# One transformer layer: GLA, HGRN and latent-attention mixers, then gated feed-forward

A Trainium2 kernel in Tile, and a series of changes to it. Each change is traced through the code, then its result is given.

The kernel first multiplies the scaled input by projection weights, each fp32 operand being split into a float32r high part and a low remainder so that mm3 forms three matmuls per product. Weight chunks stream from nc.sync through three-slot rings, ScalarE makes the high part, and VectorE, in places with GpSimd, makes the low part. Mixer outputs pass through an output projection, and bridge interleaves that with normalisation, transposes and the feed-forward products, using item lists with work placed before (pre_) or after (post) each item. Matmul results sit in four acc and four aux PSUM slots, and general tiles come from 62 u slots and a smaller m tag. The scheduler derives semaphore waits from the reads and writes in traced order and gives each tile its slot at its first write.

## The inputs

The reference program's inputs, by name, type and shape:

~~~text
x: float32 [1, 512, 2048]
positions: int32 [1, 512]
attn_pre_norm: float32 [1, 2048]
w_in: float32 [1, 2048, 4688]
gla_gate_w2: float32 [1, 16, 256]
gla_gate_b: float32 [1, 256]
gla_out_norm: float32 [1, 128]
hgrn_lb_logits: float32 [1, 512]
hgrn_out_norm: float32 [1, 128]
mla_q_norm: float32 [1, 512]
mla_wq_b: float32 [1, 512, 1536]
mla_kv_norm: float32 [1, 512]
mla_wkv_b: float32 [1, 512, 2048]
mla_out_norm: float32 [1, 1024]
w_out: float32 [1, 2048, 2048]
attn_post_norm: float32 [1, 2048]
ffn_pre_norm: float32 [1, 2048]
w_gate: float32 [1, 2048, 5632]
w_up: float32 [1, 2048, 5632]
w_down: float32 [1, 5632, 2048]
ffn_post_norm: float32 [1, 2048]
~~~

## The kernel

This version passes the check below. Parts that the changes do not touch are left out, as marked.

~~~python
from contextlib import ExitStack
import numpy as np
import concourse.bass as bass
import concourse.tile as tile
from concourse import mybir
F32 = mybir.dt.float32
F32R = mybir.dt.float32r
I32 = mybir.dt.int32
U8 = mybir.dt.uint8
AF = mybir.ActivationFunctionType
ALU = mybir.AluOpType
PSUM = bass.MemoryType.PSUM
P = 128
S = 512
D = 2048
KT = D // P
DFF = 5632
FT = DFF // P
EPS = 1e-6
NTT = S // P
NU = 62
NMIX = 15
NEXT = 22
NR = 3
NHU = 30
NEA = 8
NPRE = 26
NUNIT = FT
NLAST = 6
NWARM = 0
LEVELS = (64, 32, 16, 8, 4, 2, 1)
O_GQ, O_GK, O_GV, O_GLOW, O_GOUT = 0, 256, 512, 1024, 1040
O_HQ, O_HF, O_HI, O_HOUT = 1552, 2064, 2576, 3088
O_QC, O_KVC, O_KPE = 3600, 4112, 4624
C_PRE, C_POST, C_FFN = 0, 16, 32
C_MQ, C_MKV, C_MO = 48, 52, 56
C_GO, C_HO, C_LB, C_GB = 64, 65, 66, 70
C_INVF, C_SGN = 72, 73
NCC = 74
TWO_PI = 2.0 * np.pi
M23 = float(1.5 * 2 ** 23)
M34 = float(1.5 * 2 ** 34)
def _bits12(v):
    m, e = np.frexp(v)
    return float(np.ldexp(np.floor(m * 4096.0), e - 12))
CW1 = _bits12(TWO_PI)
CW2 = _bits12(TWO_PI - CW1)
CW3 = float(np.float32(TWO_PI - CW1 - CW2))
class Net:
    def __init__(self, tc, t, out):
        self.tc = tc
        self.nc = tc.nc
        self.t = t
        self.out = out
        self.uid = 0
    def nm(self, s):
        self.uid += 1
        return f"{s}{self.uid}"
    def u(self, dt=F32):
        return self.U.tile([P, 512], dt, tag="u", name=self.nm("u"))
    def mx(self, dt=F32):
        return self.M.tile([P, 512], dt, tag="m", name=self.nm("m"))
    def sm(self, n=4, dt=F32):
        return self.C.tile([P, 8], dt, tag="small", name=self.nm("sm"), bufs=20)[:, :n]
    def acc(self):
        return self.PA.tile([P, 512], F32, tag="acc", name=self.nm("acc"))
    def aux(self):
        return self.PX.tile([P, 512], F32, tag="aux", name=self.nm("aux"))
    def hp(self, off=40000):
        return self.tc.high_priority(off)
    def wload(self, src, n=1024):
        st = self.R.tile([P, 1024], F32, tag="ws", name=self.nm("ws"), bufs=NR)[:, :n]
        self.nc.sync.dma_start(st, src)
        return st
    def whi(self, st, n=1024):
        h = self.R.tile([P, 1024], F32R, tag="wh", name=self.nm("wh"), bufs=NR)[:, :n]
        self.nc.scalar.activation(h, st, AF.Copy)
        return h
    def wlo(self, st, h, n=1024, pool=0):
        nc = self.nc
        lo = self.R.tile([P, 1024], F32R, tag="wl", name=self.nm("wl"), bufs=NR)[:, :n]
        d = n - pool
        nc.vector.tensor_tensor(lo[:, :d], st[:, :d], h[:, :d], op=ALU.subtract)
        if pool:
            nc.gpsimd.tensor_tensor(lo[:, d:], st[:, d:], h[:, d:], op=ALU.subtract)
        return lo
    def wsplit(self, src, n=1024):
        with self.hp():
            st = self.wload(src, n)
            h = self.whi(st, n)
            return h, self.wlo(st, h, n)
    def mm3(self, ps, ah, al, bh, bl, start, stop):
        mm = self.nc.tensor.matmul
        mm(ps, lhsT=ah, rhs=bh, start=start, stop=False)
        mm(ps, lhsT=ah, rhs=bl, start=False, stop=False)
        mm(ps, lhsT=al, rhs=bh, start=False, stop=stop)
    def split(self, src, hi=None, lo=None, alloc=None):
        alloc = alloc or self.u
        hi = alloc(F32R) if hi is None else hi
        lo = alloc(F32R) if lo is None else lo
        self.nc.scalar.activation(hi, src, AF.Copy)
        self.nc.vector.tensor_tensor(lo, src, hi, op=ALU.subtract)
        return hi, lo
    def gemm_fm(self, w, blk, xs, evac, ps=None):
        nk = len(xs)
        ps = ps or [self.acc(), self.acc()]
        for kc in range(nk // 4):
            wh, wl = self.wsplit(w[blk, kc])
            for k4 in range(4):
                k = kc * 4 + k4
                xh, xl = xs[k]
                for c in range(2):
                    sl = slice(k4 * 256 + c * P, k4 * 256 + (c + 1) * P)
                    self.mm3(ps[c], wh[:, sl], wl[:, sl], xh, xl, k == 0, k == nk - 1)
        with self.hp():
            for c in range(2):
                evac(c, ps[c])
    def gemm_tm(self, w, blk, xs, evac):
        nk = len(xs)
        ps = [self.acc() for _ in range(NTT)]
        for kc in range(nk // 2):
            wh, wl = self.wsplit(w[blk, kc])
            for k2 in range(2):
                k = kc * 2 + k2
                xh, xl = xs[k]
                ws = slice(k2 * 512, (k2 + 1) * 512)
                for tt in range(NTT):
                    ts = slice(tt * P, (tt + 1) * P)
                    self.mm3(ps[tt], xh[:, ts], xl[:, ts], wh[:, ws], wl[:, ws],
                             k == 0, k == nk - 1)
        with self.hp():
            for tt in range(NTT):
                evac(tt, ps[tt])
    def rstd(self, ss, n, cols, eng=None):
        nc = self.nc
        eng = eng or nc.vector
        v = self.sm(cols)
        nc.vector.tensor_scalar(v, ss, 1.0 / n, EPS, op0=ALU.mult, op1=ALU.add)
        ii = self.sm(cols, I32)
        nc.vector.tensor_scalar(ii, v.bitcast(I32), 1, None, op0=ALU.logical_shift_right)
        y = self.sm(cols)
        nc.vector.tensor_scalar(y.bitcast(I32), ii, -1.0, 1597463007.0,
                                op0=ALU.mult, op1=ALU.add)
        w = self.sm(cols)
        eng.tensor_scalar(v, v, -0.5, None, op0=ALU.mult)
        for _ in range(3):
            eng.tensor_tensor(w, y, y, op=ALU.mult)
            eng.tensor_tensor(w, w, v, op=ALU.mult)
            if eng is nc.vector:
                eng.scalar_tensor_tensor(y, w, 1.5, y, op0=ALU.add, op1=ALU.mult)
            else:
                eng.tensor_scalar(w, w, 1.5, None, op0=ALU.add)
                eng.tensor_tensor(y, y, w, op=ALU.mult)
        return y
    def colsum(self, sqs, ps=None):
        ps = self.aux()[:, :NTT] if ps is None else ps
        for tt in range(NTT):
            for i, sq in enumerate(sqs):
                self.nc.tensor.matmul(ps[:, tt:tt + 1], lhsT=sq[:, tt * P:(tt + 1) * P],
                                      rhs=self.one, start=i == 0, stop=i == len(sqs) - 1)
        return ps
    def bcast(self, r):
        ps = self.aux()
        for tt in range(NTT):
            self.nc.tensor.matmul(ps[:, tt * P:(tt + 1) * P],
                                  lhsT=r[:, tt:tt + 1].broadcast_to([P, P]),
                                  rhs=self.ident, start=True, stop=True)
        return ps
    def colrms(self, sqs, n):
        return self.rstd(self.colsum(sqs), n, NTT)
    def run(self, ctx):
        tc, nc, t = self.tc, self.nc, self.t
        E = ctx.enter_context
        self.C = E(tc.tile_pool(name="cst", bufs=1))
        self.R = E(tc.tile_pool(name="ring", bufs=1))
        self.U = E(tc.tile_pool(name="uni", bufs=NU))
        self.PA = E(tc.tile_pool(name="pacc", bufs=4, space=PSUM))
        self.PX = E(tc.tile_pool(name="paux", bufs=4, space=PSUM))
        nc.scalar.preload_act_table_set("natural_log_exp_and_others")
        self.consts()
        with tc.tile_pool(name="mix", bufs=NMIX) as self.M:
            c = lambda shape, dt, name: self.M.tile(shape, dt, name=name, bufs=1)
            self.rmask = c([P, 512], F32, "rmask")
            self.causal = c([P, 640], F32, "causal")
            self.w2 = c([P, 256], F32, "w2")
            self.rbx = c([P, 512], F32, "rbx")
            self.kph = c([P, 512], F32R, "kph")
            self.kpl = c([P, 512], F32R, "kpl")
            self.mixer()
        with tc.tile_pool(name="ec", bufs=1, reuse_waits="tile") as self.EC:
            self.wout()
        with tc.tile_pool(name="ext", bufs=NEXT, reuse_waits="tile") as self.M:
            self.down()
    def consts(self):
        nc, t = self.nc, self.t
        c = lambda shape, dt, name: self.C.tile(shape, dt, name=name)
        self.col = c([P, NCC], F32, "col")
        nc.scalar.dma_start(self.col, t["cols"])
        self.ident = c([P, P], F32, "ident")
        nc.scalar.dma_start(self.ident, t["ident"])
        self.one = c([P, 1], F32, "one")
        nc.gpsimd.memset(self.one, 1.0)
        self.lmask = c([P, 7 * 64], U8, "lmask")
    def g(self, i):
        return self.col[:, i:i + 1]
    def load_xk(self, k):
        nc, t = self.nc, self.t
        with self.hp():
            st = self.mx()
            nc.sync.dma_start(st, t["xT"][k])
            xh, xl = self.u(F32R), self.u(F32R)
            nc.scalar.activation(xh, st, AF.Copy, scale=self.g(C_PRE + k))
            nc.vector.scalar_tensor_tensor(xl, st, self.g(C_PRE + k), xh,
                                           op0=ALU.mult, op1=ALU.subtract)
            self.x.append((xh, xl))
        if k == 0:
            self.xss = st
            nc.scalar.activation(st, st, AF.Square)
        else:
            nc.scalar.activation(st, st, AF.Square)
            (nc.vector if k % 2 else nc.gpsimd).tensor_tensor(self.xss, self.xss, st, op=ALU.add)
    def first_blocks(self, w, evac):
        nc, t = self.nc, self.t
        self.x = []
        wz = self.mx(F32R)
        nc.vector.memset(wz.bitcast(F32), 0.0)
        wp = self.aux()
        for i in range(NWARM):
            nc.tensor.matmul(wp, lhsT=wz[:, :P], rhs=wz, start=True, stop=True)
        ps = [[self.acc(), self.acc()] for _ in range(2)]
        for kc in range(KT // 4):
            for b in range(2):
                if kc == 0 and b == 0:
                    self.load_xk(0)
                wh, wl = self.wsplit(w[b, kc])
                if kc == 0 and b == 0:
                    for k in range(1, 4):
                        self.load_xk(k)
                if b == 1 and kc < 3:
                    for k in range(kc * 4 + 4, kc * 4 + 8):
                        self.load_xk(k)
                for k4 in range(4):
                    k = kc * 4 + k4
                    xh, xl = self.x[k]
                    for c in range(2):
                        sl = slice(k4 * 256 + c * P, k4 * 256 + (c + 1) * P)
                        self.mm3(ps[b][c], wh[:, sl], wl[:, sl], xh, xl, k == 0, k == KT - 1)
        self.rx = self.C.tile([P, NTT], F32, name="rx")
        with self.hp():
            nc.vector.tensor_copy(self.rx, self.colrms([self.xss], D))
            nc.scalar.copy(self.rbx, self.bcast(self.rx))
        for b in range(2):
            for c in range(2):
                evac(c, ps[b][c])
        lm = self.mx(I32)[:, :7 * 64]
        nc.scalar.dma_start(lm, t["lmask"])
        nc.vector.tensor_copy(self.lmask, lm)
        nc.scalar.dma_start(self.rmask, t["rmask"])
        nc.scalar.dma_start(self.causal, t["causal"])
        nc.scalar.dma_start(self.w2[64:80, :], t["w2"])
    def mixer(self):
        nc, t = self.nc, self.t
        wf, wt = t["wf"], t["wt"]
        def scaled(dst, fn=None, mul=None):
            def ev(c, ps):
                o = self.u()
                dst.append(o)
                if mul is None:
                    nc.vector.tensor_tensor(o, ps, self.rbx, op=ALU.mult)
                else:
                    nc.vector.scalar_tensor_tensor(o, ps, mul, self.rbx,
                                                   op0=ALU.mult, op1=ALU.mult)
                if fn is not None:
                    nc.scalar.activation(o, o, fn)
            return ev
        def tokmaj(dst, fn=AF.Copy):
            def ev(tt, ps):
                o = self.u()
                dst.append(o)
                nc.scalar.activation(o, ps, fn, scale=self.rx[:, tt:tt + 1])
            return ev
        hf, hq, hi, gk, gq, gv, qc, kvc = ([] for _ in range(8))
        self.first_blocks(wf, scaled(hf))
        for b in range(2, 4):
            self.gemm_fm(wf, b, self.x, scaled(hq, AF.Silu))
        self.gemm_tm(wt, 0, self.x, tokmaj(hi))
        self.prep_lb()
        y = [None] * 16
        done = []
        def hgrn(h):
            k, b = self.hgrn_prep(h, hf[h])
            yield
            yield from self.gla_group(hq[h], k, b, 1.0, [(hi, h, 0, P, 4 + h)], done)
        def gla(p):
            b = self.gla_prep(p, kpe)
            yield
            yield from self.gla_group(gq[p], gk[p], b, 1.0 / 16.0,
                                      [(gv, 2 * p, 0, 64, 2 * p),
                                       (gv, 2 * p + 1, 64, 128, 2 * p + 1)], done)
        def weave(*gens):
            gens = list(gens)
            while gens:
                for g in list(gens):
                    if next(g, 0) == 0:
                        gens.remove(g)
# ... lines 306 to 332 left out
        def finish():
            for idx, o, r in done:
                sg = gates[2 + idx // 4]
                hs = slice(idx % 4 * P, (idx % 4 + 1) * P)
                for c in range(NTT):
                    cs = slice(c * P, (c + 1) * P)
                    nc.vector.scalar_tensor_tensor(o[:, cs], o[:, cs], r[:, c:c + 1],
                                                   sg[c][:, hs], op0=ALU.mult, op1=ALU.mult)
                y[idx] = o
# ... lines 342 to 348 left out
    def prep_lb(self):
        nc = self.nc
        lg = self.col[:, C_LB:C_LB + 4]
        c = lambda n: self.C.tile([P, 4], F32, name=n)
        e, lb, self.lba, self.lbc, self.lbn = c("lbe"), c("lbv"), c("lba"), c("lbc"), c("lbn")
        nc.vector.tensor_tensor(e, lg, lg, op=ALU.subtract)
        nc.scalar.activation(e, e, AF.Exp)
        nc.vector.reciprocal(lb, e)
        nc.vector.tensor_tensor(e, e, lb, op=ALU.mult)
        nc.vector.tensor_tensor(lb, e, e, op=ALU.subtract)
        nc.vector.tensor_scalar(self.lba, lb, 1e-18, None, op0=ALU.max)
        nc.scalar.activation(self.lba, self.lba, AF.Ln)
# ... lines 361 to 363 left out
        nc.vector.tensor_scalar(self.lbn, self.lba, -1.0, None, op0=ALU.mult)
    def softlog(self, src, bias=0.0):
        nc = self.nc
        l = self.mx()
        nc.scalar.activation(l, src, AF.Abs, bias=bias)
        nc.scalar.activation(l, l, AF.Exp, scale=-1.0)
        nc.scalar.activation(l, l, AF.Ln, bias=1.0)
        return l
    def scan(self, lg):
        b = self.mx()
        self.nc.vector.tensor_tensor_scan(b, self.rmask, lg, 0.0, op0=ALU.mult, op1=ALU.add)
        return b
    def hgrn_prep(self, h, x):
        nc = self.nc
        l = self.softlog(x)
        nc.vector.scalar_tensor_tensor(x, x, 0.0, l, op0=ALU.min, op1=ALU.subtract)
        nc.vector.tensor_scalar(x, x, self.lbc[:, h:h + 1], None, op0=ALU.add)
        l2 = self.softlog(x, self.lbn[:, h:h + 1])
        nc.vector.scalar_tensor_tensor(l, x, self.lba[:, h:h + 1], l2, op0=ALU.max, op1=ALU.add)
        b = self.scan(l)
        nc.scalar.activation(x, l, AF.Exp)
        nc.vector.tensor_scalar(x, x, -1.0, 1.0, op0=ALU.mult, op1=ALU.add)
        return x, b
    def low80(self):
        nc, t = self.nc, self.t
        ps = self.acc()
        for kc in range(2):
            wh, wl = self.wsplit(t["w80"][kc], 640)
            for k8 in range(8):
                k = kc * 8 + k8
                sl = slice(k8 * 80, (k8 + 1) * 80)
                self.mm3(ps[:80, :], wh[:, sl], wl[:, sl], *self.x[k], k == 0, k == KT - 1)
        o = self.u()
        with self.hp():
            nc.vector.tensor_tensor(o[:80], ps[:80], self.rbx[:80], op=ALU.mult)
        return o
    def gla_prep(self, p, low):
        nc = self.nc
        ps = self.aux()
        nc.tensor.matmul(ps, lhsT=self.w2[64:80, p * P:(p + 1) * P], rhs=low[64:80, :],
                         start=True, stop=True)
        z = self.mx()
        nc.scalar.activation(z, ps, AF.Identity, bias=self.g(C_GB + p))
        l = self.softlog(z)
        nc.vector.scalar_tensor_tensor(z, z, 0.0, l, op0=ALU.min, op1=ALU.subtract)
        return self.scan(z)
    def gla_group(self, q, k, b, esc, heads, done):
# ... lines 411 to 413 left out
        A = []
        for (_, _, p0, p1, _) in heads:
# ... lines 416 to 420 left out
            nc.vector.tensor_tensor(
                a.rearrange("p (c i) -> p c i", c=NTT), ps.rearrange("p (c i) -> p c i", c=NTT),
                self.ident.rearrange("p (o i) -> p o i", o=1).broadcast_to([P, NTT, P]),
                op=ALU.mult)
            A.append(a)
        pair = nh == 2
        kts = [self.mx(), self.mx()]
        for li, s in enumerate(LEVELS):
# ... lines 429 to 463 left out
            else:
                qt = self.M.tile([P, 256], F32, tag="qt", name=self.nm("qt"), bufs=4)
# ... lines 466 to 532 left out
    def rope_tables(self):
# ... lines 534 to 536 left out
        V = nc.vector
# ... lines 538 to 554 left out
    def rope(self, x, p1, y):
        nc = self.nc
        xs = self.mx()
        for b in range(0, p1, 64):
            nc.scalar.copy(xs[b:b + 32], x[b + 32:b + 64])
            nc.scalar.copy(xs[b + 32:b + 64], x[b:b + 32])
        nc.gpsimd.tensor_tensor(xs[:p1], xs[:p1], self.sinT[:p1], op=ALU.mult)
        nc.vector.tensor_tensor(y[:p1], x[:p1], self.cosT[:p1], op=ALU.mult)
        nc.vector.tensor_tensor(y[:p1], y[:p1], xs[:p1], op=ALU.add)
    def rope_k(self, low):
        nc = self.nc
        y = self.mx()
        self.rope(low, 64, y)
        nc.scalar.copy(y[64:128], y[0:64])
        self.split(y, self.kph, self.kpl)
# ... lines 570 to 582 left out
    def mla(self, qn, kvn, y):
# ... lines 584 to 592 left out
                def ev_v(tt, ps):
                    o = self.u()
                    nc.scalar.copy(o, ps)
                    v.append(o)
# ... lines 597 to 650 left out
        def transp(s, nk):
            pt = self.aux()
            for c in range(0, nk, P):
                nc.tensor.transpose(pt[:, c:c + P], s[:, c:c + P], self.ident)
            pT = self.mx()
            nc.scalar.copy(pT[:, :nk], pt[:, :nk])
            return pT
# ... lines 658 to 684 left out
        NUN = 8 * NTT
# ... lines 686 to 699 left out
    def wout_chunk(self, y, b, kc, ps, ts=slice(0, S)):
        wh, wl = self.wsplit(self.t["wo"][b, kc])
        for k4 in range(4):
            k = kc * 4 + k4
            yh, yl = y[k]
            for c in range(2):
                sl = slice(k4 * 256 + c * P, k4 * 256 + (c + 1) * P)
                self.mm3(ps[c][:, ts], wh[:, sl], wl[:, sl], yh[:, ts], yl[:, ts],
                         k % 8 == 0, k % 8 == 7)
# ... lines 709 to 725 left out
    def wout(self):
# ... lines 727 to 729 left out
        with ExitStack() as ea:
            self.M = ea.enter_context(tc.tile_pool(name="ea", bufs=NEA, reuse_waits="tile"))
# ... lines 732 to 742 left out
    def ev(self):
        return self.EC.tile([P, 256], F32, tag="ev", name=self.nm("ev"), bufs=5)
    def gv(self):
        return self.EC.tile([P, 512], F32, tag="g", name=self.nm("g"), bufs=4)
    def bridge(self, q01, ea):
        tc, nc, t, y = self.tc, self.nc, self.t, self.y
        H = (slice(0, 256), slice(256, 512))
        tt_ = nc.vector.tensor_tensor
        x2d, hd, pcd = t["x2d"], t["hd"], t["pcd"]
        ss = self.C.tile([P, 16], F32, name="ss2")
# ... lines 753 to 755 left out
        hq = lambda: self.M.tile([P, 256], F32, tag="hq", name=self.nm("hq"), bufs=12)
        rm = [self.EC.tile([P, 256], F32, name=f"rm{i}") for i in range(2)]
        r2 = [self.EC.tile([P, 256], F32, name=f"r2{i}") for i in range(2)]
        def at(d, i, f, *args):
            d.setdefault(i, []).append((f, args))
        def ocolsum():
            rs["o"] = self.colsum([self.ssum])
        def orstd():
            rs["o"] = self.rstd(rs["o"], 1024, NTT)
        def obcast():
            rs["o"] = self.bcast(rs["o"])
        def ocopy():
            self.rbm = self.u()
            nc.scalar.copy(self.rbm, rs["o"])
        def ofix(k):
            m, q = self.ms[k], q01[k // 2][k % 2]
            nc.gpsimd.tensor_tensor(q, q, self.rbm, op=ALU.mult)
            nc.gpsimd.tensor_tensor(m, m, q, op=ALU.add)
            sq = mss if k == 0 else q
            nc.scalar.activation(sq, m, AF.Square)
            if k:
                nc.gpsimd.tensor_tensor(mss, mss, sq, op=ALU.add)
        def wout_mm(b, kc, hf):
            def f(wh, wl):
                if kc % 2 == 0:
                    al = self.aux if kc else self.acc
                    ps[b, hf, kc // 2] = al()[:, :256], al()[:, :256]
                p = ps[b, hf, kc // 2]
                for k4 in range(4):
                    k = kc * 4 + k4
                    yh, yl = y[k]
                    for c in range(2):
                        sl = slice(k4 * 256 + c * P, k4 * 256 + (c + 1) * P)
                        self.mm3(p[c], wh[:, sl], wl[:, sl], yh[:, H[hf]], yl[:, H[hf]],
                                 k % 8 == 0, k % 8 == 7)
            return f
        def evac(b, hf):
            if hf == 0:
                self.ms += [self.u(), self.u()]
            m = [self.ms[2 * b + c][:, H[hf]] for c in range(2)]
            for c in range(2):
                tt_(m[c], ps[b, hf, 1][c], self.rbm[:, H[hf]], op=ALU.mult)
            for c in range(2):
                tt_(m[c], m[c], ps[b, hf, 0][c], op=ALU.add)
            sqs[b, hf] = []
            for c in range(2):
                sq = hq()
                nc.scalar.activation(sq, self.ms[2 * b + c][:, H[hf]], AF.Square)
                if b < 7:
                    nc.gpsimd.tensor_tensor(mss[:, H[hf]], mss[:, H[hf]], sq, op=ALU.add)
                sqs[b, hf].append(sq)
        def colsum(hf):
            p = self.aux()
            for i in range(2):
                tt = 2 * hf + i
                ws = [mss[:, tt * P:(tt + 1) * P]]
                ws += [q[:, i * P:(i + 1) * P] for q in sqs[7, hf]]
                for j, wq in enumerate(ws):
                    nc.tensor.matmul(p[:, i:i + 1], lhsT=wq, rhs=self.one,
                                     start=j == 0, stop=j == len(ws) - 1)
            rs[hf] = p[:, :2]
        def rstd(hf):
            rs[hf] = self.rstd(rs[hf], D, 2)
        def bcast(hf):
            p = self.aux()
            for i in range(2):
                nc.tensor.matmul(p[:, i * P:(i + 1) * P],
                                 lhsT=rs[hf][:, i:i + 1].broadcast_to([P, P]),
                                 rhs=self.ident, start=True, stop=True)
            rs[hf] = p[:, :256]
        def rcopy(dst, hf):
            nc.scalar.copy(dst[hf], rs[hf])
        xr = {}
        def xload(hf, k):
            xr[k] = hq()
            nc.sync.dma_start(xr[k], t["xT"][k][:, H[hf]])
        def xk(hf, k):
            m, x = self.ms[k][:, H[hf]], xr.pop(k)
            nc.vector.scalar_tensor_tensor(m, m, self.g(C_POST + k), rm[hf],
                                           op0=ALU.mult, op1=ALU.mult)
            nc.gpsimd.tensor_tensor(m, x, m, op=ALU.add)
        trp = {}
        def tr(kq, tt):
            p = trp[kq, tt] = self.aux()
            for k4 in range(4):
                nc.tensor.transpose(p[:, k4 * P:(k4 + 1) * P],
                                    self.ms[kq * 4 + k4][:, tt * P:(tt + 1) * P], self.ident)
        def trout(kq, tt):
            p = trp.pop((kq, tt))
            o, q = self.mx(), self.mx()
            nc.scalar.copy(o, p)
            nc.sync.dma_start(x2d[tt, kq], o)
            nc.scalar.activation(q, o, AF.Square, accum_out=ss[:, 4 * tt + kq:4 * tt + kq + 1])
        def rstd2(hf):
            r = self.sm(2)
            nc.vector.reduce_sum(r, ss[:, 8 * hf:8 * hf + 8].rearrange("p (t k) -> p t k", t=2),
                                 axis=mybir.AxisListType.X)
            rs[hf] = self.rstd(r, D, 2)
        A = {n: [None] * 8 for n in ("A11", "A12", "A22", "S1", "S2", "S3", "S4")}
        def asplit(n, k, x):
            a = A[n][k] = self.u(F32R)
            nc.scalar.activation(a[:, :256], x, AF.Copy)
            at(pre_, cur[0] + 1, tt_, a[:, 256:], x, a[:, :256], ALU.subtract)
        def uk(hf, k):
            m = self.ms[k][:, H[hf]]
            nc.vector.scalar_tensor_tensor(m, m, self.g(C_FFN + k), r2[hf],
                                           op0=ALU.mult, op1=ALU.mult)
            if hf == 0:
                asplit(("A11", "A12")[k // 8], k % 8, m)
        sv = {}
        def spair(k, part):
            a11, a21 = (self.ms[k][:, h] for h in H)
            a12, a22 = (self.ms[k + 8][:, h] for h in H)
            if part == 0:
                s1, s2, s3 = hq(), hq(), hq()
                tt_(s3, a11, a21, op=ALU.subtract)
                tt_(s1, a21, a22, op=ALU.add)
                asplit("S3", k, s3)
                tt_(s2, s1, a11, op=ALU.subtract)
                asplit("S1", k, s1)
                sv[k] = s2
            else:
                s4, s2 = hq(), sv.pop(k)
                tt_(s4, a12, s2, op=ALU.subtract)
                asplit("S2", k, s2)
                asplit("S4", k, s4)
# ... lines 882 to 885 left out
        def tmp():
            return self.EB.tile([P, 1024], F32, tag="wt", name=self.nm("wt"), bufs=4)
        def tdiff(u, o, a, b):
            d = un[u]
            d[o] = tmp()
            tt_(d[o], d[a], d[b], op=ALU.subtract)
        def early(u, n):
            if n < 3:
                un[u][SRC[n]] = self.wload(wgu[u, n - 1])
            elif n == 6:
                tdiff(u, "t2", "22", "t1")
            elif n == 7:
                tdiff(u, "t3", "22", "12")
            elif n == 3:
                tdiff(u, "t4", "t2", "21")
        def raws(u):
# ... lines 902 to 904 left out
            for q in (2, 3):
                st = self.EB.tile([P, 1024], F32, tag="wsx", name=self.nm("wsx"), bufs=3)
                nc.sync.dma_start(st, wgu[u, q])
                d["12" if q == 2 else "22"] = st
            if u < NPRE:
                d["21"] = self.wload(wgu[u, 1])
                d["p1"], d["g"] = self.ev(), self.gv()
                nc.sync.dma_start(d["p1"], pcd[u, 0])
                nc.sync.dma_start(d["g"][:, :256], pcd[u, 1])
        SRC = {1: "11", 2: "21", 6: "t2", 7: "t3", 5: "t1", 3: "22", 4: "t4"}
        KIND = {1: "A11", 2: "A12", 3: "S4", 4: "A22", 5: "S1", 6: "S2", 7: "S3"}
        def prod(u, n, pre):
            def f(wh, wl):
                cnt[0] += 1
                p = (self.acc if pre or cnt[0] % 2 else self.aux)()[:, :256]
                for k in range(8):
                    a, c = A[KIND[n]][k], slice(k * P, (k + 1) * P)
                    self.mm3(p, wh[:, c], wl[:, c], a[:, :256], a[:, 256:], k == 0, k == 7)
                un[u][n] = p
            return f
        def pevac(u, n, pre):
            d = un[u]
            p = d.pop(n)
            if n == 1:
                d["p1"] = self.ev()
                nc.scalar.copy(d["p1"], p)
                if pre:
                    nc.sync.dma_start(pcd[u, 0], d["p1"])
            elif n == 2:
                if pre:
                    tt_(d["p1"], p, d["p1"], op=ALU.add)
                    nc.sync.dma_start(pcd[u, 1], d["p1"])
                else:
                    d["g"] = self.gv()
                    tt_(d["g"][:, :256], p, d["p1"], op=ALU.add)
# ... lines 940 to 944 left out
                tt_(d["u3"], p, d["u2"], op=ALU.add)
            elif n == 5:
                d["v"] = self.gv()
                tt_(d["v"][:, :256], p, d["u2"], op=ALU.add)
                tt_(d["v"][:, 256:], p, d["u3"], op=ALU.add)
            elif n == 3:
                tt_(d["v"][:, :256], p, d["v"][:, :256], op=ALU.add)
            else:
                tt_(d["g"][:, 256:], d["u3"], p, op=ALU.subtract)
                nc.scalar.activation(d["g"], d["g"], AF.Silu)
        def hout(u):
            d = un[u]
            tt_(d["v"], d["v"], d["g"], op=ALU.mult)
            nc.sync.dma_start(hd[u], d["v"])
            un[u] = None
        items = [(lambda b=b, kc=kc: self.wload(t["wo"][b, kc]), wout_mm(b, kc, hf), 256)
                 for hf in range(2) for b in range(2, 8) for kc in range(4)]
        NB = 24
        at(post, 0, ocolsum)
        at(pre_, 2, orstd)
        at(post, 3, obcast)
        at(pre_, 5, ocopy)
        for k in range(4):
            at(pre_, 5 + 2 * k, ofix, k)
        for hf in range(2):
            o = hf * NB
            for b in range(2, 8):
                at(pre_, o + 4 * (b - 2) + 5, evac, b, hf)
            z = o + NB
            at(post, z + 1, colsum, hf)
            at(pre_, z + 3, rstd, hf)
            at(post, z + 4, bcast, hf)
            at(pre_, z + 6, rcopy, rm, hf)
            for k in range(KT):
                at(pre_, z + 4 + k // 2, xload, hf, k)
                at(pre_, z + 6 + k // 2, xk, hf, k)
            for kq in range(4):
                for tt in range(2):
                    at(post, z + 9 + 2 * kq, tr, kq, 2 * hf + tt)
                    at(pre_, z + 10 + 2 * kq, trout, kq, 2 * hf + tt)
            at(pre_, z + 17, rstd2, hf)
            at(post, z + 18, bcast, hf)
            at(pre_, z + 20, rcopy, r2, hf)
            if hf == 0:
                for k in range(KT):
                    at(pre_, z + 20 + k // 2, uk, hf, k)
            else:
                for k in range(8):
                    at(pre_, z + 20 + 3 * k, uk, hf, k)
                    at(pre_, z + 20 + 3 * k, uk, hf, k + 8)
                    at(pre_, z + 21 + 3 * k, spair, k, 0)
                    at(pre_, z + 22 + 3 * k, spair, k, 1)
        for u0 in range(0, NPRE, 4):
            for n in (1, 2):
                for u in range(u0, min(u0 + 4, NPRE)):
                    i = len(items)
                    items.append((lambda u=u, n=n: self.wload(wgu[u, n - 1]), prod(u, n, True), 256))
                    at(pre_, i + 1, pevac, u, n, True)
        npre = len(items)
        tops = {}
        for u in range(NUNIT):
            for n in ((6, 7, 5, 3, 4) if u < NPRE else (1, 2, 6, 7, 5, 3, 4)):
                i = len(items)
                if n == 6:
                    at(tops, i - 2, raws, u)
                    at(tops, i - 1, tdiff, u, "t1", "12", "11")
                at(tops, i, early, u, n)
                items.append((lambda u=u, n=n: un[u][SRC[n]], prod(u, n, False), 0))
                at(pre_, i + 1, pevac, u, n, False)
            at(pre_, i + 2, hout, u)
        srcs, his, los = [], [], []
        nt = 0
        for i in range(len(items) + 2):
            cur[0] = i
            n = min(i + 3, len(items))
            while len(srcs) < n:
                srcs.append(items[len(srcs)][0]())
            while len(his) < n:
                his.append(self.whi(srcs[len(his)]))
            for f, args in sorted(pre_.get(i, ()), key=lambda v: v[0] is not rcopy):
                f(*args)
            if i + 5 == npre:
                nt = npre - 2
                ea.close()
                self.EB = ea.enter_context(tc.tile_pool(name="eb", bufs=1, reuse_waits="tile"))
            while nt and nt <= i + 3:
                for f, args in tops.get(nt, ()):
                    f(*args)
                nt += 1
            while len(los) < n:
                j = len(los)
                los.append(self.wlo(srcs[j], his[j], 1024, items[j][2]))
            if i < len(items):
                items[i][1](his[i], los[i])
                his[i] = los[i] = srcs[i] = None
            for f, args in post.get(i, ()):
                f(*args)
    def down(self):
        nc, t = self.nc, self.t
        hs = []
        def load(k):
            h = self.u() if k < NHU else self.mx()
            nc.sync.dma_start(h, t["hd"][k])
            hs.append(h)
        for k in range(4):
            load(k)
        gr, x2 = [], {}
        def loads():
            for i in range(4):
                gr.append(self.u())
                nc.scalar.dma_start(gr[i], t["grow"][:, i * 512:(i + 1) * 512].broadcast_to([P, 512]))
            for tt in range(NTT):
                for c in range(4):
                    x2[tt, c] = self.u()
                    nc.scalar.dma_start(x2[tt, c], t["x2d"][tt, c])
        fg, ssc = {}, {}
        def evac(p, tt, ps):
            if p == 0:
                ssc[tt] = self.C.tile([P, 4], F32, name=f"ssc{tt}")
            for c in range(2):
                cc = p * 2 + c
                f = self.u()
                nc.scalar.activation(f, ps[c], AF.Square, accum_out=ssc[tt][:, cc:cc + 1])
                nc.vector.tensor_tensor(f, ps[c], gr[cc], op=ALU.mult)
                fg[tt, cc] = f
        for p in range(2):
            ps = {tt: (self.acc(), self.aux()) for tt in range(NTT)}
            nlast = NLAST if p else 0
            for k in range(FT - nlast):
                wh, wl = self.wsplit(t["wd"][p, k])
                if p == 0 and k + 4 < FT:
                    load(k + 4)
                with self.hp():
                    hh, hl = self.split(hs[k], alloc=self.mx if p or k > 16 else self.u)
                if p == 0 and k == 24:
                    loads()
                for tt in range(NTT):
                    ts = slice(tt * P, (tt + 1) * P)
                    for c in range(2):
                        cs = slice(c * 512, (c + 1) * 512)
                        self.mm3(ps[tt][c], hh[:, ts], hl[:, ts], wh[:, cs], wl[:, cs],
                                 k == 0, k == FT - 1)
            if not p:
# ... lines 1088 to 1091 left out
            for k in range(FT - nlast, FT):
                with self.hp():
                    st = self.wload(t["wd"][p, k])
                    last.append((self.split(hs[k], alloc=self.mx), [self.split(st[:, :512]),
                                                     self.split(st[:, 512:])]))
            for tt in range(NTT):
                ts = slice(tt * P, (tt + 1) * P)
# ... lines 1099 to 1105 left out
                for cc in range(4):
                    nc.vector.scalar_tensor_tensor(fg[tt, cc], fg[tt, cc], r, x2[tt, cc],
                                                   op0=ALU.mult, op1=ALU.add)
                    nc.sync.dma_start(self.out[tt * P:(tt + 1) * P, cc * 512:(cc + 1) * 512],
                                      fg[tt, cc])
def _fm(w, cols=None):
    if cols is not None:
        w = w[:, cols]
    k, n = w.shape
    return np.ascontiguousarray(
        w.reshape(k // 512, 4, P, n // 256, 256).transpose(3, 0, 2, 1, 4)
    ).reshape(n // 256, k // 512, P, 1024)
def _tm(w, cols):
    w = w[:, cols]
    k, n = w.shape
    return np.ascontiguousarray(
        w.reshape(k // 256, 2, P, n // 512, 512).transpose(3, 0, 2, 1, 4)
    ).reshape(n // 512, k // 256, P, 1024)
def _r(a, n):
    return np.arange(a, a + n)
def _layout(i):
# ... lines 1127 to 1152 left out
    a["wd"] = np.ascontiguousarray(
        f["w_down"][0].reshape(FT, P, 2, 1024).transpose(2, 0, 1, 3))
    a["w2"] = np.ascontiguousarray(f["gla_gate_w2"][0])
    a["pos"] = np.ascontiguousarray(f["positions"].reshape(1, S))
    a["grow"] = np.ascontiguousarray(f["ffn_post_norm"].reshape(1, D))
    T = lambda n: f[n][0].reshape(-1, P).T
    invf = np.float32(10000.0) ** (-np.arange(0, 64, 2, dtype=np.float32) / np.float32(64.0))
    sgn = np.where(np.arange(P) % 64 < 32, -1.0, 1.0).astype(np.float32)
    a["cols"] = np.ascontiguousarray(np.concatenate([
        T("attn_pre_norm"), T("attn_post_norm"), T("ffn_pre_norm"), T("mla_q_norm"),
        T("mla_kv_norm"), T("mla_out_norm"), T("gla_out_norm"), T("hgrn_out_norm"),
        T("hgrn_lb_logits"), T("gla_gate_b"), np.tile(invf, 4)[:, None], sgn[:, None]], axis=1))
# ... lines 1165 to 1173 left out
def kernel(**inputs):
# ... lines 1175 to 1178 left out
    t = {n: nc.dram_tensor(n + "_in", v.shape, mybir.dt.from_np(v.dtype),
                           kind="ExternalInput").ap() for n, v in arrays.items()}
    for n, shape in (("x2d", (4, 4, P, 512)), ("hd", (FT, P, 512)), ("pcd", (NPRE, 2, P, 256))):
        t[n] = nc.dram_tensor(n, shape, F32, kind="Internal").ap()
    out = nc.dram_tensor("out_y", (S, D), F32, kind="ExternalOutput").ap()
# ... lines 1184 to 1188 left out
~~~

## The check

Each version is built for the chip and then run in the instruction-level simulator with its race detector on. The run must end, and the outputs must be finite and agree with the reference within bounds. A version can fail by a data race (a PSUM bank conflict among them), a semaphore race, a deadlock, NaN or inf, wrong values, a read of memory that it has not written, or a refusal by the build. The simulator fills memory that was never written with NaN and refuses most reads of bytes that still belong to an earlier tile. Tile gives a tile its slot at its first write; tiles of one tag take their slots in the order in which the code first writes them, while other ready work may be reordered; a deadlock over slots is found when the kernel is built.

## Change 1, to the kernel above

~~~diff
--- before.py
+++ after.py
@@ -195,7 +195,8 @@
         nc, t = self.nc, self.t
         c = lambda shape, dt, name: self.C.tile(shape, dt, name=name)
         self.col = c([P, NCC], F32, "col")
-        nc.scalar.dma_start(self.col, t["cols"])
+        with self.hp():
+            nc.sync.dma_start(self.col, t["cols"])
         self.ident = c([P, P], F32, "ident")
         nc.scalar.dma_start(self.ident, t["ident"])
         self.one = c([P, 1], F32, "one")
@@ -253,11 +254,11 @@
             for c in range(2):
                 evac(c, ps[b][c])
         lm = self.mx(I32)[:, :7 * 64]
-        nc.scalar.dma_start(lm, t["lmask"])
+        nc.sync.dma_start(lm, t["lmask"])
         nc.vector.tensor_copy(self.lmask, lm)
-        nc.scalar.dma_start(self.rmask, t["rmask"])
-        nc.scalar.dma_start(self.causal, t["causal"])
-        nc.scalar.dma_start(self.w2[64:80, :], t["w2"])
+        nc.sync.dma_start(self.rmask, t["rmask"])
+        nc.sync.dma_start(self.causal, t["causal"])
+        nc.sync.dma_start(self.w2[64:80, :], t["w2"])
     def mixer(self):
         nc, t = self.nc, self.t
         wf, wt = t["wf"], t["wt"]
~~~

The change issues the loads of self.col, lm, self.rmask, self.causal and self.w2 from nc.sync instead of nc.scalar, and puts the self.col load at high priority. Two things are to be checked: whether the load of self.col is complete before load_xk reads it through self.g, and whether the slot that lm waits for is freed without needing any load queued behind it on nc.sync.

`nc.sync.dma_start(self.col, t["cols"])` writes all 74 columns of a tile that has a slot of its own in the pool "cst", so the load waits for no release. It is traced in consts, before any load_xk. Each `nc.scalar.activation(xh, st, AF.Copy, scale=self.g(C_PRE + k))` is a traced reader of that tile and waits on the load's semaphore. The Trainium skill's page "DMA: Bandwidth & Descriptors" says that the full increment means all data has landed, whichever queue issued it.

Tag "m" has 15 slots. Before lm, first_blocks writes wz and sixteen st tiles, 17 in all, so lm is the eighteenth and needs three releases. With NWARM at 0, wz is finished after its memset. Each st for k = 1 to 15 is finished after its add into self.xss; only the k = 0 tile lives on until colsum.

Those adds need xT and self.col loads, traced earlier and at high priority. Weight loads among them wait on ws slots, which whi and wlo free, and whi and wlo wait on wh and wl slots that mm3 frees. None reads lm, and self.rmask, self.causal and self.w2 have single slots of their own, so no circle forms.

Verdict: it passes the check.

Result: the version passed the check.

## Change 2, to the kernel above

This one passes the check and is taken as given; a later change starts from it.

~~~diff
--- before.py
+++ after.py
@@ -219,6 +219,18 @@
         else:
             nc.scalar.activation(st, st, AF.Square)
             (nc.vector if k % 2 else nc.gpsimd).tensor_tensor(self.xss, self.xss, st, op=ALU.add)
+    def wfirst(self, src):
+        nc = self.nc
+        r = [self.R.tile([P, 1024], dt, tag=tag, name=self.nm(tag), bufs=NR)
+             for dt, tag in ((F32, "ws"), (F32R, "wh"), (F32R, "wl"))]
+        for k in range(4):
+            st, h, lo = (v[:, k * 256:(k + 1) * 256] for v in r)
+            with self.hp():
+                nc.sync.dma_start(st, src[:, k * 256:(k + 1) * 256])
+                nc.scalar.activation(h, st, AF.Copy)
+                nc.vector.tensor_tensor(lo, st, h, op=ALU.subtract)
+            self.load_xk(k)
+        return r[1], r[2]
     def first_blocks(self, w, evac):
         nc, t = self.nc, self.t
         self.x = []
~~~

## Change 3, on top of change 1

~~~diff
--- before.py
+++ after.py
@@ -27,7 +27,7 @@
 NPRE = 26
 NUNIT = FT
 NLAST = 6
-NWARM = 0
+NWARM = 4
 LEVELS = (64, 32, 16, 8, 4, 2, 1)
 O_GQ, O_GK, O_GV, O_GLOW, O_GOUT = 0, 256, 512, 1024, 1040
 O_HQ, O_HF, O_HI, O_HOUT = 1552, 2064, 2576, 3088
@@ -198,7 +198,6 @@
         with self.hp():
             nc.sync.dma_start(self.col, t["cols"])
         self.ident = c([P, P], F32, "ident")
-        nc.scalar.dma_start(self.ident, t["ident"])
         self.one = c([P, 1], F32, "one")
         nc.gpsimd.memset(self.one, 1.0)
         self.lmask = c([P, 7 * 64], U8, "lmask")
@@ -220,6 +219,21 @@
         else:
             nc.scalar.activation(st, st, AF.Square)
             (nc.vector if k % 2 else nc.gpsimd).tensor_tensor(self.xss, self.xss, st, op=ALU.add)
+    def wfirst(self, src):
+        nc = self.nc
+        r = [self.R.tile([P, 1024], dt, tag=tag, name=self.nm(tag), bufs=NR)
+             for dt, tag in ((F32, "ws"), (F32R, "wh"), (F32R, "wl"))]
+        for k in range(4):
+            st, h, lo = (v[:, k * 256:(k + 1) * 256] for v in r)
+            if k == 0:
+                self.load_xk(0)
+            with self.hp():
+                nc.sync.dma_start(st, src[:, k * 256:(k + 1) * 256])
+                nc.scalar.activation(h, st, AF.Copy)
+                nc.vector.tensor_tensor(lo, st, h, op=ALU.subtract)
+            if k:
+                self.load_xk(k)
+        return r[1], r[2]
     def first_blocks(self, w, evac):
         nc, t = self.nc, self.t
         self.x = []
@@ -232,11 +246,9 @@
         for kc in range(KT // 4):
             for b in range(2):
                 if kc == 0 and b == 0:
-                    self.load_xk(0)
-                wh, wl = self.wsplit(w[b, kc])
-                if kc == 0 and b == 0:
-                    for k in range(1, 4):
-                        self.load_xk(k)
+                    wh, wl = self.wfirst(w[b, kc])
+                else:
+                    wh, wl = self.wsplit(w[b, kc])
                 if b == 1 and kc < 3:
                     for k in range(kc * 4 + 4, kc * 4 + 8):
                         self.load_xk(k)
@@ -253,6 +265,7 @@
         for b in range(2):
             for c in range(2):
                 evac(c, ps[b][c])
+        nc.sync.dma_start(self.ident, t["ident"])
         lm = self.mx(I32)[:, :7 * 64]
         nc.sync.dma_start(lm, t["lmask"])
         nc.vector.tensor_copy(self.lmask, lm)
~~~

The change sets NWARM to 4, loads the first weight chunk in quarters through a new wfirst, and moves the self.ident load to after the evac loop of first_blocks. Two things are to be checked: whether wfirst writes every column of its wh and wl tiles that mm3 reads, and whether self.ident is written before each matmul that reads it, the one in bcast included.

The loop in wfirst runs k = 0 to 3 over columns `k * 256:(k + 1) * 256`, so the load, the Copy activation and the subtract each cover 4 × 256 = 1024 columns. mm3 reads 128-column slices starting at `k4 * 256 + c * P`, the last ending at column 1024, and self.x holds four pairs by then. The four warm-up matmuls read only wz, which its memset has filled. That part holds.

The load in consts is deleted, so the only writer of self.ident is `nc.sync.dma_start(self.ident, t["ident"])` after the evac loop. Ahead of that loop stands `nc.scalar.copy(self.rbx, self.bcast(self.rx))`, and bcast issues four matmuls with `rhs=self.ident`.

Waits follow traced order. When those four matmuls are traced, self.ident has no writer, so they wait for self.rx but for no load of the identity. The later load is ordered after them, as a write following a read. The matmuls therefore read an identity tile that nothing has filled, and on a chip self.rbx would be built from leftover bytes.

Verdict: it reads memory that it has not written, or goes out of bounds.

Result: the version read memory that it had not written, or went out of bounds.

~~~text
RuntimeError: Attempt to read data for sbuf tensor ident_73 (id: 7) accessed memory that's uninitialized
~~~

## Change 4, on top of change 2

~~~diff
--- before.py
+++ after.py
@@ -195,7 +195,8 @@
         nc, t = self.nc, self.t
         c = lambda shape, dt, name: self.C.tile(shape, dt, name=name)
         self.col = c([P, NCC], F32, "col")
-        nc.scalar.dma_start(self.col, t["cols"])
+        with self.hp():
+            nc.sync.dma_start(self.col, t["cols"])
         self.ident = c([P, P], F32, "ident")
         nc.scalar.dma_start(self.ident, t["ident"])
         self.one = c([P, 1], F32, "one")
@@ -243,11 +244,9 @@
         for kc in range(KT // 4):
             for b in range(2):
                 if kc == 0 and b == 0:
-                    self.load_xk(0)
-                wh, wl = self.wsplit(w[b, kc])
-                if kc == 0 and b == 0:
-                    for k in range(1, 4):
-                        self.load_xk(k)
+                    wh, wl = self.wfirst(w[b, kc])
+                else:
+                    wh, wl = self.wsplit(w[b, kc])
                 if b == 1 and kc < 3:
                     for k in range(kc * 4 + 4, kc * 4 + 8):
                         self.load_xk(k)
~~~

The change makes first_blocks call wfirst for its first weight chunk, so quarters alternate with load_xk calls, and loads self.col from nc.sync at high priority. Two things are to be checked: whether wfirst has written all four quarters of its wh and wl tiles and filled self.x before mm3 reads them, and whether self.col is loaded before the scaled activation in load_xk reads it.

The loop in wfirst handles columns `k * 256:(k + 1) * 256` for k = 0 to 3, so the load, the Copy activation and the subtract together cover 4 × 256 = 1024 columns of its three ring tiles. Each pass ends with `self.load_xk(k)`, which appends one pair, so self.x has four pairs at the return. The loop over k4 then reads 128-column slices up to column 1023 and self.x[0] to self.x[3]. All those writes are traced before these reads, so every matmul waits for the quarter it uses. Slots suffice up to there: one of three per ring tag, eight of 62 u slots, and five of 15 m slots with wz counted.

The load of self.col writes all 74 columns of a tile with its own slot, so at high priority on nc.sync it waits for no release. It is traced in consts, before wfirst calls load_xk. The activation with `scale=self.g(C_PRE + k)` reads that tile and therefore waits for the load's completion semaphore. The move to nc.sync leaves this dependency in place.

Verdict: it passes the check.

Result: the version passed the check.

## Change 5, to the kernel above

~~~diff
--- before.py
+++ after.py
@@ -981,19 +981,19 @@
             for kq in range(4):
                 for tt in range(2):
                     at(post, z + 9 + 2 * kq, tr, kq, 2 * hf + tt)
-                    at(pre_, z + 10 + 2 * kq, trout, kq, 2 * hf + tt)
-            at(pre_, z + 17, rstd2, hf)
-            at(post, z + 18, bcast, hf)
-            at(pre_, z + 20, rcopy, r2, hf)
+                    at(pre_, z + 10 + 2 * kq + tt, trout, kq, 2 * hf + tt)
+            at(pre_, z + 18, rstd2, hf)
+            at(post, z + 19, bcast, hf)
+            at(pre_, z + 21, rcopy, r2, hf)
             if hf == 0:
                 for k in range(KT):
-                    at(pre_, z + 20 + k // 2, uk, hf, k)
+                    at(pre_, z + 21 + k // 2, uk, hf, k)
             else:
                 for k in range(8):
-                    at(pre_, z + 20 + 3 * k, uk, hf, k)
-                    at(pre_, z + 20 + 3 * k, uk, hf, k + 8)
-                    at(pre_, z + 21 + 3 * k, spair, k, 0)
-                    at(pre_, z + 22 + 3 * k, spair, k, 1)
+                    at(pre_, z + 21 + 3 * k, uk, hf, k)
+                    at(pre_, z + 21 + 3 * k, uk, hf, k + 8)
+                    at(pre_, z + 22 + 3 * k, spair, k, 0)
+                    at(pre_, z + 23 + 3 * k, spair, k, 1)
         for u0 in range(0, NPRE, 4):
             for n in (1, 2):
                 for u in range(u0, min(u0 + 4, NPRE)):
~~~

The change schedules the second trout of each pair one item later, and moves rstd2, the bcast and rcopy for r2, uk and spair one item later. Two things are to be checked: whether the four aux slots suffice while tr's tiles await trout, and whether both halves of every A11 and A12 tile are written before the first prod that reads them.

For each kq, tr takes two aux tiles in post of item z + 9 + 2 * kq. trout now reads them in pre_ of z + 10 + 2 * kq and z + 11 + 2 * kq, and pre_ runs before post, so both are read before the next tr. For hf = 0, z is 24, and wout_mm of the second pass holds two more aux tiles from kc = 2 until evac three items later. The peak is in post of items 35 and 39: 2 + 2 = 4, which equals the four slots.

`at(pre_, z + 21 + k // 2, uk, hf, k)` puts uk for k = 6 and 7 at item 24 + 21 + 3 = 48. There asplit writes `a[:, :256]` of A11[6] and A11[7] and defers the subtract that fills `a[:, 256:]` to `cur[0] + 1`, item 49.

Items 0 to 47 are wout_mm, so item 48 is prod for u = 0, n = 1. Its mm3 reads `a[:, 256:]` for all eight k before that subtract is traced. Nothing orders the read after the write, and those recycled u bytes still belong to an earlier tile. A12[6] and A12[7] have the same fault at item 52, four items later.

Verdict: it reads memory that it has not written, or goes out of bounds.

Result: the version read memory that it had not written, or went out of bounds.

~~~text
RuntimeError: Attempt to read data for sbuf tensor u1439_7575 (id: 1172) accessed memory that's potentially conflicting with
  - u971_4980 (line 60, 
~~~
